# A change to a kernel

A Trainium2 kernel in raw Bass. Each change is traced through the code before it is run; then its result is given, and at the end why.

## The inputs

From the reference program:

~~~python
D_MODEL = 1024
BATCH = 1
SEQ = 256
DEPTH = 2
CTX_LEN = 256
GRID_W = 64
HEAD_DIM = D_MODEL // 16
N_FOURIER_GROUPS = 4
N_NA_HEADS = 4
N_GLA_HEADS = 4
N_GQA_HEADS = 4
N_GQA_KV_HEADS = 2
GQA_GROUP = N_GQA_HEADS // N_GQA_KV_HEADS
GLA_DK = HEAD_DIM // 2
GLA_DV = HEAD_DIM
GLA_GATE_RANK = 16
GLA_TAU = 16.0
GLA_CHUNK = 64
NA_ROWS = 8
NA_COLS = 16
Q_BLOCK = 128
D_FF = 256 * ((8 * D_MODEL // 3 + 255) // 256)
ROPE_THETA = 10000.0
EPS = 1e-6
N_MOD = 9
W_FOURIER = N_FOURIER_GROUPS * HEAD_DIM
W_NA = N_NA_HEADS * HEAD_DIM
W_GLA = N_GLA_HEADS * GLA_DV
W_GQA = N_GQA_HEADS * HEAD_DIM
D_MIX = W_FOURIER + W_NA + W_GLA + W_GQA
D_IN = sum(w for _, w in IN_LAYOUT)
N_META = 16
MIX_WIDTH = D_MODEL
FOX_WIDTH = MIX_WIDTH // 2
RET_WIDTH = MIX_WIDTH - FOX_WIDTH
FOX_HEAD_DIM = 64
FOX_HEADS = FOX_WIDTH // FOX_HEAD_DIM
RET_HEADS = 4
RET_HEAD_DIM = RET_WIDTH // RET_HEADS
D_FF_2 = -(-8 * D_MODEL // (3 * 256)) * 256
BLOCK_Q = 128
RET_CHUNK = 128
def setup_inputs(seed=0):
    out = dict(first_inputs(seed))
    for name, value in second_inputs(seed + 1).items():
        if name != "x":
            out[name + "_2"] = value
    return out
def setup_inputs(seed=0):
    import zlib
    import numpy as np
    out = dict(_drawn_inputs(seed))
    spreads = {}
    factors = {'na_q_norm': 8.0,
     'na_k_norm': 8.0,
     'na_rpb': 8.0,
     'gla_b_gate_f': 7.765,
     'gla_b_gate_b': 7.277,
     'gqa_q_norm': 8.0,
     'gqa_k_norm': 8.0,
     'ret_gn_2': 4.833,
     'ffn_norm_2': 2.835,
     'final_norm_2': 2.667}
    for name, (base, spread) in spreads.items():
        noise = np.random.default_rng([zlib.crc32(name.encode()), seed]).standard_normal(out[name].shape)
        drawn = base * np.exp(spread * noise) if base else spread * noise
        out[name] = jnp.asarray(drawn.astype(out[name].dtype))
    for name, factor in factors.items():
        out[name] = (out[name] * factor).astype(out[name].dtype)
    return out
~~~

## The kernel

This version passes the check below. Parts that the changes do not touch are left out, as marked.

~~~python
import itertools
import math
from contextlib import ExitStack
import numpy as np
import concourse.bass as bass
import concourse.mybir as mybir
F32 = mybir.dt.float32
F32R = mybir.dt.float32r
I32 = mybir.dt.int32
ALU = mybir.AluOpType
ACT = mybir.ActivationFunctionType
AX = mybir.AxisListType
P = 128
# ... lines 14 to 17 left out
N1 = NX + NZ
# ... lines 19 to 81 left out
C_ONES64, C_IDENT, C_PERM64 = (P * i + 2 for i in range(1, 4))
C_COS1 = 4 * P + 2
C_SIN1 = C_COS1 + SEQ
CONSTS = C_SIN1 + SEQ
# ... lines 86 to 162 left out
def build(nc, A, old=None):
    ev = Events(*(old or (None, None)))
    ctx = ExitStack()
    with ctx:
        top = [nc.sbuf_base + (-nc.sbuf_base) % 64]
        def sb(name, cols, dt=F32, over=None):
            if over is None:
                over = top[0] = -(-top[0] // 64) * 64
                top[0] += cols * mybir.dt.size(dt)
            place_of[name] = over
            return nc.alloc_sbuf_tensor_at(name, [P, cols], dt, offset=over)[:, :]
        place_of = {}
        def sem(name):
            return ctx.enter_context(nc.semaphore(name))
        def made(name, *key, by=1, frees=None, unit=None):
            if name not in ev.sems:
                ev.sems[name] = sem(name)
            ev.count[name] = ev.count.get(name, 0) + by
            ev.table[(name, *key)] = (name, ev.count[name])
            if frees is not None:
                ev.table[("free",) + frees] = (name, ev.count[name])
            if unit is not None:
                ev.table[("unit_used", unit)] = (name, ev.count[name])
            return ev.sems[name], by
        def when(name, *key):
            if ev.counting:
                return high_parts, 1
            family, value = ev.known[(name, *key)]
            if family not in ev.sems:
                ev.sems[family] = sem(family)
            return ev.sems[family], value
        def bank(*key):
            return psum[ev.bank_known.get(key, 0)]
        resid = sb("resid", KC * (META + N1)).rearrange("p (c n) -> p c n", c=KC)
        const = sb("const", CONSTS)
        small = sb("small", SMALL)
        eps_one = sb("eps_one", 2)
        ring = sb("ring", LOADED * UNIT).rearrange("p (s n) -> p s n", s=LOADED)
        low = sb("ring_low", LOADED * UNIT, F32R, over=place_of["ring"]).rearrange("p (s n) -> p s n", s=LOADED)
        high = sb("ring_high", SPLIT * UNIT, F32R)
        high_f = high.bitcast(F32).rearrange("p (s n) -> p s n", s=SPLIT)
        high = high.rearrange("p (s n) -> p s n", s=SPLIT)
        xr = sb("x_parts", 2 * KC * N1, F32R)
        xf = sb("x_place", 2 * KC * N1, F32, over=place_of["x_parts"])
# ... lines 207 to 211 left out
        hid_r = sb("hidden_parts", HID, F32R, over=top[0])
        arena = sb("arena", 15488)
        proj1 = arena[:, 0:NSLOT1 * N1].rearrange("p (c n) -> p c n", c=NSLOT1)
        parts1 = sb("mixed_parts", NSLOT1 * N1, F32R, over=place_of["arena"]).rearrange("p (c n) -> p c n", c=NSLOT1)
        v1 = arena[:, NSLOT1 * N1:NSLOT1 * N1 + 4 * NV1].rearrange("p (t n) -> p t n", t=4)
        parts2 = sb("mixed_parts2", NSLOT2 * N2, F32R, over=place_of["arena"]).rearrange("p (c n) -> p c n", c=NSLOT2)
# ... lines 218 to 223 left out
        neg_parts = sb("neg_parts", N2, F32R, over=place_of["arena"] + (13952 + 3 * N2) * 4)
        scaled = arena[:, 0:KC * N1].rearrange("p (c n) -> p c n", c=KC)
        first_mod = arena[:, KC * N1:KC * N1 + FIRST_SLOTS * 2 * KC * P].rearrange("p (s k n) -> p s k n", s=FIRST_SLOTS, k=KC)
        mod_flat = sb("mod_ring", MOD_RING * D)
# ... lines 228 to 233 left out
        csilu = sb("csilu", 2 * D).rearrange("p (s n) -> p s n", s=2)
        gla_s = sb("gla_scores", 2 * D, F32, over=place_of["csilu"]).rearrange("p (h t n) -> p h t n", h=4, t=4)
        junk = sb("mod_products", 2 * D, mybir.dt.bfloat16).rearrange("p (s n) -> p s n", s=2)
        khat_state = sb("khat_state", D, F32, over=place_of["mod_products"])
        khat = khat_state[:, 0:512].rearrange("p (t n) -> p t n", t=4)
        state = khat_state[:, 512:1024].rearrange("p (g n) -> p g n", g=2)
        mod = sb("mod", DEPTH * 2 * NMOD * KC).rearrange("p (l s n) -> p l s n", l=DEPTH, s=2)
        dft = sb("dft", DFT)
        masks = sb("masks", LEVELS * P, I32).rearrange("p (v n) -> p v n", v=LEVELS)
# ... lines 243 to 253 stand in the diff
        flog_w = narrow[:, N2:N2 + 8 * NARROW].rearrange("p (b n) -> p b n", b=8)
        shifted_by = sb("shifted_by", 4).rearrange("p (b n) -> p b n", b=2)
        v_sums = shifted_by.rearrange("p b n -> p (b n)")
        early_r = sb("early_parts", 2 * KC * (NX + 2), F32R, over=place_of["arena"] + 11264 * 4).rearrange(
            "p (k c n) -> p k c n", k=2, c=KC)
        stat = sb("softmax_stats", 4 * 8).rearrange("p (b e n) -> p b e n", b=2, e=2)
        c_cols = sb("c_cols", 2 * KC, over=place_of["softmax_stats"]).rearrange("p (c s) -> p c s", c=KC)
        one_hot = sb("one_hot", 8, F32R)
# ... lines 262 to 280 left out
        def cst(at, n=P, rows=P):
            return const[0:rows, at:at + n]
# ... lines 283 to 295 left out
        def after(tag):
# ... lines 297 to 303 left out
            if name == "ffn1":
                return [6, 7], both, META, ("mix1", l), (l, 3)
# ... lines 306 to 365 left out
        def first_pairs(l):
            out = []
            hi, lo = mix_parts(l)
            tm = ("mix1", l)
# ... lines 370 to 415 left out
        def norm_items(l):
            nq = N1 if l == 0 else NX
            return [(NAK, "nak", N1), (NAQ, "naq", nq), (NAK + 1, "nak", N1), (NAQ + 1, "naq", nq),
                    (GQAK, "gqak", N1), (GQAQ, "gqaq", nq), (GQAQ + 1, "gqaq", nq)]
        def root_first(l, k):
            return [i for i in means_at(l, k) if l == 1 and i == 3]
        def means_at(l, k):
            return [i for i, item in enumerate(norm_items(l)) if max(SLOT1[item[0]], 1) + 1 == k]
# ... lines 424 to 432 left out
        tile_keys = [(*pr["id"], j) for pr in every for j in range(len(pr["tiles"]))]
# ... lines 434 to 437 left out
        def _(sp):
            sp.dma_start(c_cols, A["c_cols"].rearrange("p (c s) -> p c s", c=KC)).then_inc(
                *made("c_cols_loaded", 0, by=16))
            sp.dma_start(const[:, 0:C_ONES64], A["consts"][:, 0:C_ONES64]).then_inc(*made("consts_loaded", 0, by=16))
# ... lines 442 to 454 left out
        def _(pool):
# ... lines 456 to 463 left out
            def norm(tag):
# ... lines 465 to 468 left out
                for g in groups_of(tag):
                    a, b = norm_cols(tag, g)
                    for c in range(1, KC, 2):
                        pool.wait_ge(*when("x_high" if isinstance(how[1], str) else "shifted", to, c, g))
                        pool.tensor_tensor(lo[:, c, a:b], scaled[:, c, a:b], hi[:, c, a:b].bitcast(F32),
                                           ALU.subtract).then_inc(*made("x_low_pool", to, c, g))
                        ev.table[("x_low", to, c, g)] = ev.table[("x_low_pool", to, c, g)]
            def hidden_low(tag, n, parts, l=None):
                hi, lo = hidden_parts(n, parts)
                nf = FC // parts
                for h in range(parts):
                    for f in range(nf):
                        pool.wait_ge(*when("hidden_high", tag, h, f))
                        pool.tensor_tensor(lo[:, f], fresh[:, f % 2, 0:n], hi[:, f].bitcast(F32),
                                           ALU.subtract).then_inc(*made("hidden_low", tag, h, f))
# ... lines 484 to 488 left out
            def gla_exponents(l, v, n):
# ... lines 490 to 500 left out
                pool.tensor_tensor(dq[:, :, 0, :], cv[:, :, 0, :], c_mid, ALU.subtract).then_inc(
                    *made("exponents", l, v, 0))
                pool.tensor_tensor(dq[:, :, 1, :], bv[:, :, 1, :], b_mid, ALU.subtract).then_inc(
                    *made("exponents", l, v, 1))
                pool.tensor_tensor(dk[:, :, 0, :], b_mid, bv[:, :, 0, :], ALU.subtract).then_inc(
                    *made("exponents", l, v, 2))
                pool.tensor_tensor(dk[:, :, 1, :], c_mid, cv[:, :, 1, :], ALU.subtract).then_inc(
# ... lines 508 to 512 left out
            def gla_levels(l):
# ... lines 514 to 516 left out
                pool.wait_ge(*when("projected", ("mix1", l), SLOT1[GLAK]))
                pool.wait_ge(*when("projected", ("mix1", l), SLOT1[GLAQ]))
# ... lines 519 to 523 left out
            def rope_cosines(l, i):
# ... lines 525 to 528 left out
                pool.tensor_tensor(fresh[:, 1, 0:N2], proj2[:, rope_slot(i), :], cst2(C_COS2, N2), ALU.mult).then_inc(
# ... lines 530 to 560 left out
            pool.dma_start(const[:, C_ONES64:CONSTS], A["consts"][:, C_ONES64:CONSTS]).then_inc(
# ... lines 562 to 600 left out
        def _(pe):
            taken = [0]
            bank_user = {}
            def take(*key):
                b = taken[0] % 8
                taken[0] += 1
                if b in bank_user:
                    pe.wait_ge(*when("free", *bank_user[b]))
                bank_user[b] = key
                ev.banks[key] = b
                return psum[b]
# ... lines 612 to 630 left out
            def mean_square(tag, g):
                a, b = norm_cols(tag, g)
                pe.wait_ge(*when("sumsq", *sum_key(tag, KC - 1, g)))
# ... lines 634 to 640 left out
            def gate_product(l, p, s):
# ... lines 642 to 646 left out
                if s == 0:
                    pe.wait_ge(*when("mod", l, 3))
                    shift = mod[:, l, :, 3 * KC:4 * KC].rearrange("p s c -> p c s")
                    narrow_product(take("gate_shift", l)[:, 0:2], narrow_raw(u), shift).then_inc(*made("gate_shift", l))
                else:
                    mm.then_inc(*made("proj", ("mix1", l), SLOT1[GATE], unit=u))
# ... lines 653 to 717 left out
            def start_units(tag, keys, xh, xl):
# ... lines 719 to 743 left out
                pe.matmul(means[:, NX:N1], cst(C_ONESD), sumsq[:, NX:N1], start=True, stop=True).then_inc(
# ... lines 745 to 756 left out
                pe.wait_ge(*when("consts_loaded_rest", 0))
# ... lines 758 to 762 left out
            def late_products(tag, h, nb, w, hi, lo, order):
# ... lines 764 to 770 left out
                for g, (a, b, _, _) in enumerate(groups):
                    for d in late:
                        p = take("down", tag, h, d, g)
# ... lines 774 to 790 left out
            def ffn(tag, n, parts, prev):
# ... lines 792 to 795 left out
                for h in range(parts):
                    for f in range(nf):
# ... lines 798 to 804 left out
                        for what in ("gate", "up")[h == 0 and f == 1 and begun(prev) > 2:]:
                            p = take(what, tag, h, f)
# ... lines 807 to 815 left out
                    for d in range(first_late(tag) if h == parts - 1 else KC):
                        p = take("down", tag, h, d)
# ... lines 818 to 832 left out
            def project(tag, plan, i, nx, n, src, vtemp, vtiles, prev=None, halfway=None):
                xh, xl = x_parts(nx)
                if i == 0:
                    first_units(tag, [("proj", tag, j) for j in range(begun(prev))], n, xh, xl, range(KC), prev,
                                [j for j in range(begun(prev)) if tag == ("mix1", 1) and not plan[j][3]])
                    return
                if i >= begun(prev):
                    w = weights()
                    p = take("proj", tag, i)
# ... lines 842 to 846 left out
                if i and plan[i - 1][0] == "V":
                    pe.wait_ge(*when("projected", tag, i - 1))
                    p = take("v_turned", tag, i - 1)
                    for t, (t0, tn) in enumerate(vtiles):
                        mm = pe.transpose(p[0:tn, t * P:(t + 1) * P], src[:, vtemp[i - 1], t0:t0 + tn], cst(C_IDENT))
                    mm.then_inc(*made("v_turned", tag, i - 1))
            def project_out(tag, xh, xl, n, order):
                begin = 3 if tag[0] == "out2" else 2
                first_units(tag, [("down", tag, 0, d) for d in range(begin)], n, xh, xl, order)
                for d in range(begin, first_late(tag)):
                    w = weights()
                    p = take("down", tag, 0, d)
# ... lines 859 to 862 left out
            def dft_features(l, s):
                s0 = s * NX
                for t in (1, 0):
                    p = take("dft_d", l, s, t)
# ... lines 867 to 873 left out
            def dft_tokens(l, s):
                p = take("dft_l", l, s)
                pe.wait_ge(*when("dft_ab_dve", l, s))
                pe.wait_ge(*when("dft_ab_act", l, s))
                for g in range(2):
                    for t in range(2):
                        at = C_DFTL + t * SEQ
                        mm = pe.matmul(p[:, g * SEQ:(g + 1) * SEQ], dft_ab[:, s, t, g * P:(g + 1) * P],
# ... lines 882 to 890 stand in the diff
                for ready in pr["ready"] if j == 0 else ():
                    pe.wait_ge(*when(*ready))
                ps = [take("scores", *pr["id"], j, e) for e in range(2)]
                if fox:
                    for e in range(2):
                        r = slice(HD * e, HD * e + 40)
                        h = 2 * pr["c"] + e
# ... lines 898 to 908 left out
            def turn(pr, j):
                _, nq, nk = pr["tiles"][j]
                b = tile_no[(*pr["id"], j)] % 2
                for e in range(2):
                    pe.wait_ge(*when("probs", *pr["id"], j, e))
                    p = take("turned", *pr["id"], j, e)
                    if pr["kind"] == "twin":
                        for t in range(2):
                            for kt in range(2):
                                mm = pe.transpose(p[:, kt * NZ + t * P:kt * NZ + (t + 1) * P],
                                                  probs[:, b, e, t * NZ + kt * P:t * NZ + (kt + 1) * P], cst(C_IDENT))
                    else:
                        for kt in range((nk + P - 1) // P):
                            rows = min(P, nk - kt * P)
                            mm = pe.transpose(p[0:rows, kt * P:kt * P + nq],
                                              probs[0:nq, b, e, kt * P:kt * P + rows], cst(C_IDENT, nq, nq))
                    mm.then_inc(*made("turned", *pr["id"], j, e))
            def values(pr):
# ... lines 927 to 929 left out
                p = take("attended", *pr["id"])
# ... lines 931 to 936 left out
            def gla_pairs(l, v):
                ntile = 4 if l == 0 else 2
                if v < 0:
                    pe.wait_ge(*when("projected", ("mix1", l), SLOT1[GLAQ]))
                    pe.wait_ge(*when("projected", ("mix1", l), SLOT1[GLAK]))
                else:
                    pe.wait_ge(*when("decayed", l, v))
                ps = [take("pairs", l, v, h) for h in range(4)]
# ... lines 945 to 957 left out
            def gla_khat(l):
                pe.wait_ge(*when("khat_t", l))
                p = take("khat", l)
                for g in range(2):
                    for t in range(2):
                        mm = pe.transpose(p[:, (2 * g + t) * P:(2 * g + t + 1) * P],
                                          act_out[:, 0, g * NZ + t * P:g * NZ + (t + 1) * P], cst(C_IDENT))
                mm.then_inc(*made("khat", l))
            def gla_state(l):
                pe.wait_ge(*when("khat_sb", l))
                for v in (GLAV, GLAV + P):
                    pe.wait_ge(*when("v_placed", ("mix1", l), VUNIT1[v]))
                p = take("state", l)
# ... lines 971 to 975 left out
            def gla_out(l, s, c):
                p = take("gla_out", l, s, c)
                pe.wait_ge(*when("v_placed", ("mix1", l), VUNIT1[GLAV + c * P]))
# ... lines 979 to 1003 left out
            def gates_in(l):
                pe.wait_ge(*when("wgate_loaded", 0))
                pe.wait_ge(*when("projected", ("mix1", l), SLOT1[GATE]))
# ... lines 1007 to 1012 left out
            def mixing(l, prev):
                tm = ("mix1", l)
                n = N1 if l == 0 else NX
                turns = first_tiles(l)
                for k in range(MIX_STEPS):
# ... lines 1018 to 1029 left out
                    for i in means_at(l, k - 1):
                        if i >= 4:
                            pe.wait_ge(*when("head_normed", tm, i))
# ... lines 1033 to 1097 left out
            for l in range(DEPTH):
                t1, tm, to, t2 = ("ffn1", l), ("mix1", l), ("out1", l), ("ffn2", l)
# ... lines 1100 to 1114 left out
        def _(act):
            split = [0, 0]
            def split_ahead(used):
                split[1] += used
                while split[0] < min(split[1] + SPLIT, len(SPLIT_UNITS)):
# ... lines 1120 to 1128 left out
                    act.activation(high[:, i % SPLIT], ring[:, u % LOADED], ACT.Copy).then_inc(high_parts, 1)
# ... lines 1130 to 1136 left out
            def square(tag, d, g, *ready):
# ... lines 1138 to 1142 left out
                if d >= 3:
                    act.wait_ge(*when("sumsq", *sum_key(tag, d - 2, g)))
# ... lines 1145 to 1152 left out
            def high_part(tag, out, c, n, whole, ready):
                act.wait_ge(*ready)
                act.activation(out[0][:, c, 0:n], whole, ACT.Copy).then_inc(*made("x_high", tag, c))
            def norm(tag, g, chunks):
# ... lines 1157 to 1160 left out
                for c in chunks:
                    act.wait_ge(*when("scaled", to, c, g))
                    if isinstance(m, str):
                        act.activation(hi[:, c, a:b], scaled[:, c, a:b], ACT.Copy).then_inc(*made("x_high", to, c, g))
# ... lines 1165 to 1172 left out
            def early_high(tag, d):
# ... lines 1174 to 1178 left out
                if to == ("ffn2", 1) and d == 0:
                    act.activation(hi[:, :, NX:NX + 2], mod[:, 1, 0, 6 * KC:7 * KC].unsqueeze(2).broadcast_to([P, KC, 2]), ACT.Copy).then_inc(
# ... lines 1181 to 1203 left out
            def half_out(tag, what, f):
# ... lines 1205 to 1208 left out
                act.activation(squares[:, f % 2, at:at + NX], bank(what, tag, 0, f)[:, NX:2 * NX], ACT.Copy).then_inc(
                    *made("half_out", what, f))
            def ffn(tag, n, parts):
# ... lines 1212 to 1215 left out
                for h in range(parts):
                    for f in range(nf + 1):
# ... lines 1218 to 1243 left out
                        if f >= 1:
                            act.wait_ge(*when("hidden", tag, h, f - 1))
                            act.activation(hh[:, f - 1], fresh[:, (f - 1) % 2, 0:n], ACT.Copy).then_inc(
# ... lines 1247 to 1265 left out
            def project(tag, plan, i, n, src, vtemp, l, used=1):
                kind, dst, width = plan[i][:3]
                if i and plan[i - 1][0] == "V" and (tag[0] == "b2" or (i - 1) % 2):
# ... lines 1269 to 1271 left out
                    if tag[0] == "mix1":
                        last = act.activation(v1[:, :, v0:v0 + P], p, ACT.Copy)
                    elif v0 < 512:
                        act.activation(v2[:, 0:2, v0:v0 + P], p[:, 0:2], ACT.Copy)
                        last = act.activation(v2[0:META, 2, v0:v0 + P], p[0:META, 2], ACT.Copy)
                    else:
                        for t, (_, tn) in enumerate(TILES2):
                            last = act.activation(v2[0:tn, t, v0:v0 + P], p[0:tn, t], ACT.Copy,
                                                  accum_out=v_sums[0:tn, t:t + 1])
                    last.then_inc(*made("v_placed_act", tag, i - 1, frees=("v_turned", tag, i - 1)))
                    if tag[0] == "mix1" or v0 < 512:
                        ev.table[("v_placed", tag, i - 1)] = ev.table[("v_placed_act", tag, i - 1)]
                if tag[0] == "mix1" and dst == GATE:
# ... lines 1285 to 1290 left out
                if on_act(tag, i):
                    act.wait_ge(*when("proj", tag, i))
                    p = bank("proj", tag, i)
                    func, scale = ACT.Copy, 1.0
                    if kind == "V":
                        dst, width = vtemp[i], P
                    else:
                        scale = 32 ** -0.5 if dst == GLAQ else 1.0
                        func = ACT.Silu if GLAR <= dst < GLAR + 2 else ACT.Copy
# ... lines 1300 to 1306 left out
            def head_square(tag, i, ready, x, n):
                act.wait_ge(*ready)
                if i >= 2:
                    act.wait_ge(*when("head_mean", tag, i - 2))
                act.activation(squares[:, i % 2, 0:n], x, ACT.Square).then_inc(*made("head_squares", tag, i))
            def head_root(tag, i, n):
                act.wait_ge(*when("head_mean", tag, i))
                p = bank("head_mean", tag, i)
                if i >= 2:
                    act.wait_ge(*when("head_normed", tag, i - 2))
                inverse_root(rstd[:, i % 2], p, n, (tag, i), ("head_mean", tag, i))
# ... lines 1318 to 1323 stand in the diff
                no = tile_no[key]
                for e in range(2):
                    st = stat[0:nq, no % 2, e]
                    act.wait_ge(*when("row_max", *key, e))
                    if no >= 2:
                        act.wait_ge(*when("turned", *tile_keys[no - 2], e))
                    out = probs[0:nq, no % 2, e]
# ... lines 1331 to 1348 left out
            def turned(pr, j):
# ... lines 1350 to 1354 left out
                for e in range(2):
                    act.wait_ge(*when("turned", *key, e))
                    if pr["kind"] == "twin":
                        p = bank("turned", *key, e).rearrange("p (k n) -> p k n", k=2)
                        last = act.activation(probs_t[:, e, 0:2, 0:NZ], p, ACT.Copy)
                    else:
                        p = bank("turned", *key, e).rearrange("p (k n) -> p k n", k=4)
                        full = nk // P
                        last = act.activation(probs_t[:, e, 0:full, q0:q0 + nq], p[:, 0:full, 0:nq], ACT.Copy)
                        if nk % P:
                            last = act.activation(probs_t[0:nk % P, e, full, q0:q0 + nq],
                                                  p[0:nk % P, full, 0:nq], ACT.Copy)
                    last.then_inc(*made("probs_t", *key, e, frees=("turned", *key, e)))
                ev.table[("probs_t", *key)] = ev.table[("probs_t", *key, 1)]
            def mixed_high(pr):
                act.wait_ge(*when("attended", *pr["id"]))
                act.activation(pr["hi"], bank("attended", *pr["id"])[:, pr["cols"][0]:pr["cols"][1]], ACT.Copy).then_inc(
# ... lines 1372 to 1389 left out
            def gla_squares(l, n):
                for i in range(2):
                    head_square(("gla", l), i, when("gla_out_sb", l, 1 - l, i), proj1[:, GLAQ + i, 0:n], n)
            def mixing(l):
                tm = ("mix1", l)
                n = N1 if l == 0 else NX
                turns = first_tiles(l)
                for k in range(MIX_STEPS):
                    if k == LEVEL_STEP + 2:
                        act.wait_ge(*when("khat", l))
                        p = bank("khat", l)
                        act.activation(khat, p.rearrange("p (t n) -> p t n", t=4), ACT.Copy).then_inc(
                            *made("khat_sb", l, frees=("khat", l)))
                    if k == VUNIT1[GLAV + P] + 3:
                        act.wait_ge(*when("state", l))
                        p = bank("state", l)
                        act.activation(state, p.rearrange("p (g n) -> p g n", g=2), ACT.Copy).then_inc(
# ... lines 1407 to 1411 left out
                    for i in means_at(l, k):
# ... lines 1413 to 1422 left out
                    if k == LEVEL_STEP:
                        for h in range(4):
                            act.wait_ge(*when("pairs", l, -1, h))
                            p = bank("pairs", l, -1, h)
                            act.activation(gla_s[:, h, 0:n // P], p[:, 0:n].rearrange("p (t n) -> p t n", n=P), ACT.Copy,
# ... lines 1428 to 1430 left out
                    if k == LEVEL_STEP + LEVELS + 1:
                        act.wait_ge(*when("pairs", l, LEVELS, 3))
                        for h in range(4):
                            p = bank("pairs", l, LEVELS, h)
                            act.activation(cross[:, h, 0:n // P], p[:, 0:n].rearrange("p (t n) -> p t n", n=P),
                                           ACT.Copy).then_inc(*made("gla_cross", l, h, frees=("pairs", l, LEVELS, h)))
# ... lines 1437 to 1450 left out
                    if k == len(PROJ1):
                        if l == 1:
                            gla_squares(l, n)
                        for s in range(2 - l):
# ... lines 1455 to 1457 left out
                            act.activation(out, p[:, :, 1], ACT.Copy).then_inc(*made("dft_sines", l, s))
                            act.wait_ge(*when("dft_sines", l, s))
                            act.activation(out[0:1], p[0:1, :, 0], ACT.Copy).then_inc(
                                *made("dft_ab_act", l, s, frees=("dft_d", l, s, 1)))
                    if k == len(PROJ1) + 1:
# ... lines 1463 to 1465 left out
                        for s in range(2 - l):
# ... lines 1467 to 1470 left out
                            act.activation(hi[:, 0:2, s * NX:(s + 1) * NX],
                                           bank("dft_l", l, s).rearrange("p (g n) -> p g n", g=2), ACT.Copy).then_inc(
# ... lines 1473 to 1483 left out
            def ret_high(l, h):
                n = N2 if l == 0 else NX
                act.wait_ge(*when("mix_ret", l, h))
                act.activation(parts2[:, RK + h, N2 - n:N2], proj2[:, RQ + h, N2 - n:N2], ACT.Copy).then_inc(
                    *made("x_high", ("out2", l), 4 + h))
            def second_mixing(l):
                tp = ("b2", l)
                tiles = fox_tiles(l)
                for k in range(FOX_STEPS):
# ... lines 1493 to 1515 left out
                    if k == SLOT2[FLOG] + 1:
                        act.wait_ge(*when("forget_steps", "negc", l))
                        act.wait_ge(*when("neg_cleared", l))
                        for e in range(2):
                            r = HD * e
                            act.activation(neg_parts[r:r + 8], negc[0:8, 2, :], ACT.Copy).then_inc(
                                *made("forget_act", "neg_high", l, e))
            def ret_leave(l, h):
# ... lines 1524 to 1527 left out
                act.activation(squares[:, h % 2, 0:N2], p[:, 0:N2], ACT.Square).then_inc(*made("ret_squares", l, h))
                act.activation(proj2[:, RQ + h, :], p[:, 0:N2], ACT.Copy).then_inc(
# ... lines 1530 to 1536 left out
            def first_rows(c):
# ... lines 1538 to 1540 left out
                act.activation(fresh[:, c % 2, 0:2 * P], bank("first_rows", c)[:, 0:2 * P], ACT.Copy).then_inc(
# ... lines 1542 to 1575 left out
            for l in range(DEPTH):
                t1, tm, to, t2 = ("ffn1", l), ("mix1", l), ("out1", l), ("ffn2", l)
# ... lines 1578 to 1605 left out
        def _(dve):
            split = [0, 0]
            def split_ahead(used):
                split[1] += used
                while split[0] < min(split[1] + SPLIT, len(SPLIT_UNITS)):
# ... lines 1611 to 1614 left out
                    dve.tensor_tensor(low[:, u % LOADED], ring[:, u % LOADED], high_f[:, i % SPLIT],
                                      ALU.subtract).then_inc(low_parts, 1)
# ... lines 1617 to 1642 left out
            def sum_squares(tag, d, g):
# ... lines 1644 to 1647 left out
                if d >= 2:
                    dve.wait_ge(*when("sumsq", *sum_key(tag, d - 1, g)))
                dve.tensor_tensor(sumsq[:, a:b], sumsq[:, a:b], squares[:, d % 2, a:b], ALU.add).then_inc(
# ... lines 1651 to 1654 left out
            def low_part(tag, out, c, n, whole):
                dve.wait_ge(*when("x_high", tag, c))
                dve.tensor_tensor(out[1][:, c, 0:n], whole, out[0][:, c, 0:n].bitcast(F32),
                                  ALU.subtract).then_inc(*made("x_low_dve", tag, c))
                ev.table[("x_low", tag, c)] = ev.table[("x_low_dve", tag, c)]
            def norm(tag, g, chunks):
# ... lines 1661 to 1668 left out
                for c in chunks:
# ... lines 1670 to 1672 left out
                    if c % 2:
                        e = c - 1
                        dve.wait_ge(*when("x_high", to, e, g))
# ... lines 1676 to 1682 left out
                        last.then_inc(*made("x_low_dve", to, e, g))
# ... lines 1684 to 1692 left out
            def ffn(tag, n, parts, l=None, before=None):
                nf = FC // parts
                late = tag in SCALED_LATE
                for f in range(parts * nf):
# ... lines 1697 to 1741 left out
                    else:
                        dve.tensor_tensor(fresh[:, g % 2, 0:n], act_out[:, g % 2, 0:n], p[:, 0:n], ALU.mult).then_inc(
# ... lines 1744 to 1749 left out
            def early_low(tag, d):
# ... lines 1751 to 1758 left out
                dve.wait_ge(*when("x_high", to, d, 0))
                dve.scalar_tensor_tensor(lo[:, d, a:b], resid[:, d, base + a:base + b], gains(to, how, d),
                                         hi[:, d, a:b].bitcast(F32), ALU.mult, ALU.subtract).then_inc(
# ... lines 1762 to 1837 left out
            def project(tag, plan, i, n, src, vtemp, tile=None, between=None, heads=(), items=(), rotated=()):
                kind, dst, width = plan[i][:3]
                if i == 0 and tag[0] == "mix1":
                    split_ahead(1)
                if i and plan[i - 1][0] == "V" and tag[0] == "mix1" and (i - 1) % 2 == 0:
# ... lines 1843 to 1845 left out
                    if tag[0] == "mix1":
# ... lines 1847 to 1852 left out
                if tag == ("mix1", 1) and plan[i][1] == GQAK:
                    gate = True
                elif not on_act(tag, i):
# ... lines 1856 to 1859 left out
                    if tag[0] == "b2":
                        scale = HD ** -0.5 if kind == "T" and FQ <= dst < FQ + 4 else 1.0
                        out = fresh[:, 0, 0:N2] if dst == FLOG else src[0:width, dst, 0:n]
# ... lines 1863 to 1876 left out
                    elif kind == "T" and FOUR <= dst < FOUR + 2:
# ... lines 1878 to 1885 left out
                        dve.tensor_tensor(x[:, :, P + 1:SEQ], y[:, :, P - 1:0:-1], x[:, :, P + 1:SEQ],
                                          ALU.subtract).then_inc(
# ... lines 1888 to 1902 left out
                if tag == ("mix1", 1) and i + 1 == SLOT1[GQAK]:
# ... lines 1904 to 1907 left out
                for item in rotated:
                    rope_sin(tag, item - 4, cst(C_SIN1, NX), NX)
                if dst != FLOG and (i or tag[0] != "mix1"):
                    split_ahead(1)
            def head_norm(tag, i, x, gain, n, *ready):
                dve.wait_ge(*when("rstd", (tag, i)))
                dve.wait_ge(*when(*ready))
                dve.scalar_tensor_tensor(x, x, gain, rstd[:, i % 2, 0:n], ALU.mult, ALU.mult).then_inc(
                    *made("head_normed", tag, i))
            def qk_norm(l, i):
# ... lines 1918 to 1923 stand in the diff
                    dve.wait_ge(*when("roped", tag, i - 1))
                dve.tensor_tensor(fresh[:, 0, 0:n], bank("rotated", tag, i)[:, 0:n], sin, ALU.mult).then_inc(
                    *made("rope_sin", tag, i, frees=("rotated", tag, i)))
            def rope_halves(l, i):
                tp = ("b2", l)
                dve.wait_ge(*when("projected", tp, SLOT2[rope_slot(i)]))
                if i >= 1:
                    dve.wait_ge(*when("roped", tp, i - 1))
                x, sin = proj2[:, rope_slot(i), :], cst2(C_SIN2, N2)
                for out, r in ((slice(0, HD), slice(HD, P)), (slice(HD, P), slice(0, HD))):
                    last = dve.tensor_tensor(fresh[out, 0, 0:N2], x[r], sin[r], ALU.mult)
                last.then_inc(*made("rope_sin", tp, i))
            def rope_sum(tp, i):
# ... lines 1937 to 1939 left out
                dve.tensor_tensor(x, fresh[:, 0, 0:N2], fresh[:, 1, 0:N2], ALU.add).then_inc(*made("roped", tp, i))
            def rope(tag, i, x, cos, n, *ready):
                dve.wait_ge(*when(*ready))
                dve.tensor_tensor(fresh[:, 1, 0:n], x, cos, ALU.mult).then_inc(*made("rope_cos", tag, i))
                dve.wait_ge(*when("rope_cos", tag, i))
                dve.tensor_tensor(x, fresh[:, 0, 0:n], fresh[:, 1, 0:n], ALU.add).then_inc(*made("roped", tag, i))
# ... lines 1946 to 2009 left out
            def mixed_low(pr):
                dve.wait_ge(*when("mixed_high", *pr["id"]))
                dve.tensor_tensor(pr["lo"], bank("attended", *pr["id"])[:, pr["cols"][0]:pr["cols"][1]],
                                  pr["hi"].bitcast(F32),
                                  ALU.subtract).then_inc(*made("mixed_low", *pr["id"], frees=("attended", *pr["id"])))
# ... lines 2015 to 2026 left out
            def gla_sums(l, g):
                y, e = decay[:, 1, g], decay[:, 0, g]
                dve.wait_ge(*when("gate_ln", l, g))
                dve.scalar_tensor_tensor(e, y, 0.0, e, ALU.min, ALU.subtract).then_inc(*made("gate_steps", "log_gate", l, g))
# ... lines 2031 to 2040 left out
            def gla_z(l):
                dve.wait_ge(*when("gate_sums", l, 1, 1))
                for g, edge in ((0, N1 - 1), (1, NX)):
                    dve.tensor_scalar(act_out[:, 0, g * NZ:(g + 1) * NZ], gates[:, g, NX:N1], gates[:, g, edge:edge + 1],
                                      -1.0, ALU.subtract, ALU.mult).then_inc(*made("z_exponents", l, g))
            def gla_ends(l):
                dve.wait_ge(*when("projected", ("mix1", l), SLOT1[GLAQ]))
                dve.wait_ge(*when("projected", ("mix1", l), SLOT1[GLAK]))
# ... lines 2049 to 2059 left out
            def mixing(l):
                tm, to = ("mix1", l), ("out1", l)
# ... lines 2062 to 2064 left out
                for k in range(MIX_STEPS):
                    if k + 1 in turns:
                        maxima(*turns[k + 1])
                    for i in means_at(l, k - 1):
                        if i not in root_first(l, k - 1):
                            qk_norm(l, i)
                    for i in means_at(l, k - 2):
                        if i >= 4:
                            rope(tm, i - 4, proj1[:, rope_items[i - 4], 0:NX], cst(C_COS1, NX), NX, "head_normed", tm, i)
# ... lines 2074 to 2081 left out
                    if LEVEL_STEP + 1 <= k < LEVEL_STEP + LEVELS + 1:
                        v = k - LEVEL_STEP - 1
                        dve.wait_ge(*when("masks_loaded", 0))
                        for h in range(4):
                            dve.wait_ge(*when("pairs", l, v, h))
                            p = bank("pairs", l, v, h)
                            dve.wait_ge(*(when("gla_scores", l, v - 1, h) if v else when("gla_first", l, h)))
# ... lines 2089 to 2094 stand in the diff
                    elif k + 1 in turns:
                        normalise(*turns[k + 1])
                    if k == 6:
                        gla_z(l)
                    if k == LEVEL_STEP - 1:
                        gla_ends(l)
                    if k == LEVEL_STEP + LEVELS:
# ... lines 2102 to 2114 left out
                    if k == len(PROJ1) + 1:
                        hi, lo = x_parts(N1)
                        for s in range(2 - l):
# ... lines 2118 to 2121 left out
                            dve.tensor_tensor(lo[:, 0:2, at], bank("dft_l", l, s).rearrange("p (g n) -> p g n", g=2),
                                              hi[:, 0:2, at].bitcast(F32), ALU.subtract).then_inc(
# ... lines 2124 to 2128 left out
            def gla_finish(l):
                n = N1 if l == 0 else NX
                for c in range(2):
                    x = proj1[:, GLAQ + c, 0:n]
                    head_norm(("gla", l), c, x, scalar1(l, "gla"), n, "gla_out_sb", l, 1 - l, c)
                    dve.wait_ge(*when("head_normed", ("gla", l), c))
# ... lines 2135 to 2140 left out
            def ret_low(l, h):
                n = N2 if l == 0 else NX
                to, at = ("out2", l), slice(N2 - n, N2)
                dve.wait_ge(*when("x_high", to, 4 + h))
                dve.tensor_tensor(parts2[:, RQ + h, at], proj2[:, RQ + h, at], parts2[:, RK + h, at].bitcast(F32),
                                  ALU.subtract).then_inc(*made("x_low_dve", to, 4 + h))
                ev.table[("x_low", to, 4 + h)] = ev.table[("x_low_dve", to, 4 + h)]
# ... lines 2148 to 2174 left out
            def forget_gates(l, k):
# ... lines 2176 to 2186 left out
                if k == SLOT2[FLOG] + 1:
                    dve.wait_ge(*when("forget_act", "ln", l))
                    dve.scalar_tensor_tensor(e, y, 0.0, e, ALU.min, ALU.subtract).then_inc(*made("forget_steps", "flog_log", l))
                    dve.wait_ge(*when("forget_steps", "flog_log", l))
                    dve.tensor_tensor_scan(negc[0:8, 2, :], eps_one[0:8, 1:2].broadcast_to([8, N2]), e, 0.0,
                                           ALU.mult, ALU.subtract).then_inc(*made("forget_steps", "negc", l))
                    sums = negc[0:8, 2, :]
            def forget_rest(l):
# ... lines 2195 to 2197 left out
                for e in range(2):
                    r = HD * e
                    dve.tensor_tensor(neg_parts[r + 32:r + 40], sums, neg_parts[0:8].bitcast(F32),
                                      ALU.subtract).then_inc(*made("neg_parts", l, e))
# ... lines 2202 to 2255 left out
            def first_low(c):
                to = ("ffn1", 0)
                hi, lo = parts_for(to)
                for g in range(2):
                    a, b = norm_cols(("start",), g)
                    dve.wait_ge(*when("x_high", to, c, g))
                    dve.scalar_tensor_tensor(lo[:, c, a:b], scaled[:, c, a:b], mod[:, 0, g, c:c + 1],
                                             hi[:, c, a:b].bitcast(F32), ALU.add, ALU.subtract).then_inc(
                                                 *made("x_low_dve", to, c, g))
                    ev.table[("x_low", to, c, g)] = ev.table[("x_low_dve", to, c, g)]
            for g in range(2):
# ... lines 2267 to 2274 left out
                dve.tensor_tensor(sumsq[:, a:b], scaled[:, 0, a:b], scaled[:, 1, a:b], ALU.add).then_inc(
# ... lines 2276 to 2279 left out
            first_scaled(0)
            first_low(0)
            split_ahead(1)
            for c in range(1, KC):
                first_shift_scale(c)
                first_scaled(c)
                first_low(c)
# ... lines 2287 to 2292 stand in the diff
                        *made("gain_scaled", l, name))
            dve.wait_ge(*when("gain_scaled", DEPTH - 1, "gqaq"))
            for l in range(DEPTH):
                t1, tm, to, t2 = ("ffn1", l), ("mix1", l), ("out1", l), ("ffn2", l)
                n = N1 if l == 0 else NX
                streams = BOTH if l == 0 else ONLY_X
                for h in ffn(t1, N1, 2, 0 if l == 0 else None):
                    residual(t1, l, 2, BOTH, h, FC // 2, h == 1, 0 if l == 0 else None)
# ... lines 2301 to 2340 left out
def swap_heads(w, at, axis):
    idx = np.arange(w.shape[axis])
    idx[at:at + 4 * HD] = at + np.concatenate([np.arange(HD) + HD * h for h in (0, 2, 1, 3)])
    return np.take(w, idx, axis)
# ... lines 2345 to 2431 left out
~~~

## The check

Each version is built for the chip and then run in the instruction-level simulator with its race detector on. The run must end, and the outputs must be finite and agree with the reference within bounds. A version can fail by a data race, a semaphore race, a deadlock, NaN or inf, wrong values, a read of memory that it has not written, or a refusal by the build. The simulator fills memory that was never written with NaN and refuses most reads of bytes that still belong to an earlier tile. The race detector takes semaphore waits and drains, with what follows from them, as order. Queue order serves between TensorE's matmuls and transposes, except in the row-tile case below; on another engine it does not order a compute instruction's write after an earlier compute instruction's read, whatever the distance. It also counts as data races, when nothing orders them, two engines on one PSUM bank and 32-partition quadrant, reads included; two matmuls from different row tiles of one tiling mode into one bank and quadrant; and two Pool instructions in which different Q7 cores both read or both write the same 16 partitions, the cores being counted from each operand's start partition. A wait on an engine's compute instruction covers its earlier compute instructions. Most reads of SBUF or PSUM bytes last written under another tensor's name are refused, padding included.

## Change 1, to the kernel above

~~~diff
--- before.py
+++ after.py
@@ -243,11 +243,17 @@
         wgate = sb("wgate", DEPTH * 2 * P).rearrange("p (l n) -> p l n", l=DEPTH)
         squares = sb("squares", 2 * N1).rearrange("p (b n) -> p b n", b=2)
         sumsq = sb("sumsq", N1)
+        squares_low = sb("squares_low", 2 * N1, F32R, over=place_of["squares"]).rearrange("p (b n) -> p b n", b=2)
+        ones64 = sb("ones64", 2 + P, F32R, over=place_of["const"] + 4 * (C_ONES64 - 2))[:, 2:2 + P]
+        square_high = sb("square_high", N1, F32R, over=place_of["sumsq"])
         rstd = sb("rstd", 2 * N1).rearrange("p (b n) -> p b n", b=2)
         act_out = sb("act_out", 2 * N1).rearrange("p (b n) -> p b n", b=2)
         c_wide = act_out[:, 0, 0:KC * 32].rearrange("p (c n) -> p c n", c=KC)
         fresh = sb("fresh", 2 * N1).rearrange("p (b n) -> p b n", b=2)
         zeros = fresh[:, 1, NX:N1]
+        square_high1 = sb("square_high1", N1, F32R, over=place_of["fresh"] + 4 * N1)
+        def square_high_of(i):
+            return square_high1 if i == 1 else square_high
         narrow = sb("narrow", N2 + 8 * NARROW)
         row_scale = narrow[:, 0:N2]
         gate_w = narrow[:, 16:16 + 16 * NARROW].rearrange("p (s b n) -> p s b n", s=2, b=8)
@@ -882,9 +888,17 @@
                                        dft[:, at:at + SEQ], start=(t == 0), stop=(t == 1))
                 mm.then_inc(*made("dft_l", l, s))
             def head_mean(tag, i, n):
-                pe.wait_ge(*when("head_squares", tag, i))
-                pe.matmul(take("head_mean", tag, i)[:, 0:n], cst(C_ONES64),
-                          squares[:, i % 2, 0:n], start=True, stop=True).then_inc(*made("head_mean", tag, i))
+                if tag[0] == "gla":
+                    pe.wait_ge(*when("head_squares", tag, i))
+                    pe.matmul(take("head_mean", tag, i)[:, 0:n], ones64.bitcast(F32),
+                              squares[:, i % 2, 0:n], start=True, stop=True).then_inc(*made("head_mean", tag, i))
+                    return
+                p = take("head_mean", tag, i)
+                pe.wait_ge(*when("ones64"))
+                pe.wait_ge(*when("x_low_dve", tag, "head", i))
+                pe.matmul(p[:, 0:n], ones64, square_high_of(i)[:, 0:n], start=True, stop=False)
+                pe.matmul(p[:, 0:n], ones64, squares_low[:, i % 2, 0:n], start=False, stop=True).then_inc(
+                    *made("head_mean", tag, i))
             def scores(pr, j):
                 q0, nq, nk = pr["tiles"][j]
                 fox = pr["kind"] == "fox"
@@ -1318,6 +1332,11 @@
             def qk_square(l, i):
                 tm, (slot, _, n) = ("mix1", l), norm_items(l)[i]
                 head_square(tm, i, when("projected", tm, SLOT1[slot]), proj1[:, slot, 0:n], n)
+                if i >= 2:
+                    act.wait_ge(*when("head_mean", tm, i - 1 if i > 2 else 0))
+                act.wait_ge(*when("head_squares", tm, i))
+                act.activation(square_high_of(i)[:, 0:n], squares[:, i % 2, 0:n], ACT.Copy).then_inc(
+                    *made("x_high", tm, "head", i))
             def exps(pr, j):
                 q0, nq, nk = pr["tiles"][j]
                 key = (*pr["id"], j)
@@ -1918,6 +1937,12 @@
                 slot, gain, n = norm_items(l)[i]
                 head_norm(("mix1", l), i, proj1[:, slot, 0:n], scalar1(l, gain), n, "projected", ("mix1", l),
                           SLOT1[slot])
+            def square_low(l, i):
+                tm, n = ("mix1", l), norm_items(l)[i][2]
+                dve.wait_ge(*when("x_high", tm, "head", i))
+                dve.tensor_tensor(squares_low[:, i % 2, 0:n], squares[:, i % 2, 0:n],
+                                  square_high_of(i)[:, 0:n].bitcast(F32), ALU.subtract).then_inc(
+                                      *made("x_low_dve", tm, "head", i))
             def rope_sin(tag, i, sin, n):
                 dve.wait_ge(*when("rotated", tag, i))
                 if i >= 1:
@@ -2089,6 +2114,8 @@
                             dve.copy_predicated(gla_s[:, h, 0:ntile], masks[:, v:v + 1].broadcast_to([P, ntile, P]),
                                                 p[:, 0:n].rearrange("p (t n) -> p t n", n=P)).then_inc(
                                                     *made("gla_scores", l, v, h, frees=("pairs", l, v, h)))
+                    for i in means_at(l, k):
+                        square_low(l, i)
                     if k < len(PROJ1):
                         project(tm, PROJ1, k, width1(l, PROJ1[k]), proj1, VTEMP1, turns.get(k + 1),
                                 items=root_first(l, k), rotated=[i for i in means_at(l, k - 1) if i >= 4])
@@ -2287,6 +2314,8 @@
                 if c == 1:
                     split_ahead(1)
             split_ahead(1)
+            dve.wait_ge(*when("consts_loaded_rest", 0))
+            dve.tensor_copy(ones64, cst(C_ONES64)).then_inc(*made("ones64"))
             for l in range(DEPTH):
                 for name in ("naq", "gqaq"):
                     dve.tensor_scalar(scalar1(l, name), scalar1(l, name), HD ** -0.5, None, ALU.mult).then_inc(
~~~

### Trace

1. The diff, hunk by hunk.
- Allocation: four float32r aliases, no new space. `squares_low` lies over `squares`, `ones64` over `const` at the `C_ONES64` block, `square_high` over `sumsq`, `square_high1` over `fresh` at byte `4 * N1`, which is `fresh[:, 1]`. `square_high_of(i)` picks `square_high1` for i == 1 only.
- PE `head_mean`: the "gla" tag keeps one matmul but reads `ones64.bitcast(F32)`. Other tags issue two accumulating matmuls into one bank, waiting on `ones64` and `x_low_dve (tag, "head", i)`.
- ACT `qk_square`: a new wait on `head_mean`, a self-wait on `head_squares`, a Copy into `square_high_of(i)`, an increment of `x_high`.
- DVE `square_low`: waits on `x_high`, writes `squares_low[:, i % 2]` in place over `squares[:, i % 2]`, increments `x_low_dve`.
- DVE `mixing`: calls `square_low` for `means_at(l, k)` before `project` of step k.
- DVE start: waits on `consts_loaded_rest`, copies `cst(C_ONES64)` to `ones64`, increments the new semaphore `ones64`.

2. Geometry of `ones64`. `C_ONES64, C_IDENT, C_PERM64 = P*i + 2` gives 130, 258, 386. The alias starts at byte 4 × 128 = 512 past `const`, which is 64-aligned. The slice `[2:130]` covers const columns 130 to 257. `C_IDENT` starts at 258, so the copy touches nothing else. Columns 128 and 129 are never written under the new name.

3. Who writes and reads `ones64`? The Pool DMA writes `const[:, C_ONES64:CONSTS]` and the DVE copy waits on `consts_loaded_rest`. The copy is an exact in-place overlap, so each element lands on its own address. PE waits `when("ones64")` in the mix1 branch; the gla branch follows mix1 means on PE and inherits that wait. After the copy the bytes belong to the name `ones64`, and a read through `cst(C_ONES64)` would be refused. The printed reader was replaced; other readers, if any, are in left-out lines. Both matmul operands are float32r in the new branch and float32 in the gla branch, so the types match.

4. Is `head_mean` called with tags other than "gla" and "mix1"? Such a tag would wait on an `x_low_dve` key never made. The printed callers of `head_square` use ("gla", l) and ("mix1", l); `ret_leave` squares on its own. The PE call sites are left out.

5. Reuse of `square_high` across items. Items 0, 2, 3, 4, 5, 6 share it; item 1 has its own buffer.
- i = 0: first write in the layer.
- i = 1: writes `square_high1`, no conflict with item 0.
- i = 2: waits `head_mean 0`, the last reader of `square_high`.
- i = 3: waits `head_mean 2`. i = 6: waits `head_mean 5`.
The DVE read of `square_high` in `square_low(i-1)` precedes `x_low_dve`, which PE waits on before `head_mean(i-1)`. That chain orders both readers before the overwrite.

6. Reuse of `squares[:, i % 2]`. `square_low(i)` reads it after `x_high`, which the ACT Copy increments after its own read of the same bytes. PE then reads it as `squares_low`. The next ACT Square into that slot, item i+2, has `act.wait_ge(*when("head_mean", tag, i - 2))`, and `head_mean` now rides on the second matmul, the one that reads `squares_low`. Item 1 of layer 1 has n = NX, so it writes and reads 256 columns consistently. Later users rewrite `squares` under its own name before reading.

7. Can the new waits form a cycle? `means_at` puts item i at step `max(SLOT1, 1) + 1`. The special buffer for i == 1 fits items 0 and 1 both landing at k = 2, and neither waits on `head_mean`. For i ≥ 3, ACT at step k waits on `head_mean(i-1)`. That needs `square_low(i-1)` at an earlier DVE step, which needs `x_high(i-1)` from the same step of ACT. All edges point backwards if items 2 to 6 sit at distinct rising steps. `SLOT1` is left out. On DVE, `square_low(i)` at step k needs `projected(SLOT1[slot])` from step k-1 or earlier, so DVE does not wait on its own future. PE now waits on DVE step k for `head_mean`; DVE work before `square_low` in step k is `maxima(turns[k+1])` and `qk_norm` of step k-1 items. Whether `maxima` needs a PE instruction placed after `head_mean` depends on lines 1018 to 1029, which are left out. The printed lines show no cycle.

8. `square_high` over `sumsq`: is the write ordered after the last `sumsq` reader? PE `mean_square` reads `sumsq` for the norm in front of mix1. That norm feeds the x parts, those feed the projection, and ACT's Copy follows `projected`. For layer 1, `first_units` has a special list for ("mix1", 1) and `project` has a `gate` branch, which suggests early-begun projections scaled late; the scale still comes from the mean square before `projected` is made. In the other direction, the next writer of `sumsq` is the out1 residual, which depends on mixed outputs that follow `head_normed`, hence `head_mean`. The printed `dve.tensor_tensor(sumsq, sumsq, squares, add)` reads `sumsq`; the first-chunk write (d = 0 or 1) is left out, and the wait `if d >= 2` fits a fresh start at each norm.

9. `square_high1` over `fresh[:, 1]`: who else uses those bytes?
- FFN: `fresh[:, g % 2]` is written by DVE and read by ACT and Pool (`hidden_low`). Those reads precede the down products, the residual and the norm, so they precede `projected` of mix1.
- `rope` writes `fresh[:, 1, 0:NX]` for item 4 after `head_normed 4`, which follows `head_mean 4` and so, by PE order, `head_mean 1`. It writes under the name `fresh` before reading.
- `zeros = fresh[:, 1, NX:N1]`, printed directly above the new alias. Item 1 is `(NAQ, "naq", nq)` with `nq = N1 if l == 0 else NX`. In layer 0 the Copy writes `square_high1[:, 0:N1]`, all of `fresh[:, 1]`, including columns NX to N1, which are `zeros`. In layer 1 it writes 0:NX and spares them.
Does a reader of `zeros` come after the layer-0 Copy with the clear before it? If so the read meets bytes last written as `square_high1` and is refused. If the clear falls during mixing, it has no wait on `head_mean 1` in the diff and could race. The FFN of layer 0 with n = N1 also fills `fresh[:, 1, 0:N1]`, so `zeros` must be cleared after an FFN or be used before the first one. Every line that writes or reads `zeros` is left out. A use in layer 1 only, where the Copy spares columns NX to N1, would be untouched, but the printed lines do not decide this.

10. Semaphore counts. `x_high` gains increments from ACT only and `x_low_dve` from DVE only, each through `made`, so the table renumbers all waits. `ones64` is one more semaphore with one increment. PSUM takes are unchanged in number and order; `start=True` on the first matmul and `start=False` on the second form one group in one bank.

11. Values. High plus low reproduces the squares as in the other hi/lo splits, and the constant block of 1/64-type values is a power of two.

12. Weighing. No printed line gives a certain fault. The riskiest new accesses are the layer-0 write over `zeros`, whose users are left out, and the overwrite of `square_high`, closed by `act.wait_ge(*when("head_mean", tm, i - 1 if i > 2 else 0))`. Possible faults rank as a refused read of `zeros` or `C_ONES64` first, a race on `fresh[:, 1]` second, a PE/DVE cycle third. The printed lines favour a pass.

Verdict before the run: it passes the check (chance of passing: 60 in 100).

### Result

The version passed the check. It also gave the right result on a Trainium2 chip.

## Why change 1 passed

A near version read memory that it had not written, or went out of bounds:

~~~text
RuntimeError: Attempt to read data for sbuf tensor const_50 (id: 7) accessed memory that's potentially conflicting with
  - ones64_75 (line 173, 
~~~

From that version to this one:

~~~diff
--- before.py
+++ after.py
@@ -891,5 +891,5 @@
                 if tag[0] == "gla":
                     pe.wait_ge(*when("head_squares", tag, i))
-                    pe.matmul(take("head_mean", tag, i)[:, 0:n], cst(C_ONES64),
+                    pe.matmul(take("head_mean", tag, i)[:, 0:n], ones64.bitcast(F32),
                               squares[:, i % 2, 0:n], start=True, stop=True).then_inc(*made("head_mean", tag, i))
                     return
~~~

The easiest place to break was the alias `ones64`, laid over const columns 130 to 257, the `C_ONES64` block. After `dve.tensor_copy(ones64, cst(C_ONES64))` those bytes were last written under the name `ones64`. The rule comes from the check: most reads of SBUF or PSUM bytes last written under another tensor's name are refused. So every later matmul that reads that block must read through `ones64`.

The "gla" branch of `head_mean` still needs a float32 operand, and it reads `ones64.bitcast(F32)`. The near version read `cst(C_ONES64)` there, and its message names that pair: a read of `const_50` conflicting with `ones64_75`. Before the change, `cst(C_ONES64)` was safe because the Pool DMA into `const[:, C_ONES64:CONSTS]` was the last writer. The copy itself may read `cst(C_ONES64)`, since it follows `consts_loaded_rest` and is the first write under the new name.

The refusal concerns names. The near version on a chip: not run. It would likely read the same values, if the constant survives the float32r copy unchanged.

The shared `square_high` holds through `act.wait_ge(*when("head_mean", tm, i - 1 if i > 2 else 0))`: item 2 waits on mean 0, item 3 on mean 2, item 6 on mean 5.

The trace in hindsight. Step 3 decided it: it stated that a read through `cst(C_ONES64)` would be refused after the copy and saw that the printed reader had been replaced. One sentence of step 7 is false: it lists only `maxima` and `qk_norm` as the DVE work before `square_low` in a step, but the printed `mixing` also has `rope` for items of step k-2 and the level loop, which waits on PE's `pairs`, before it. The no-cycle argument left those waits out.

Steps 4, 7, 8 and 9 rested on left-out lines: the callers of `head_mean`, `SLOT1`, the first write of `sumsq`, the users of `zeros`. Step 11 guessed "1/64-type values"; the constants are not printed.

The pass settles, for the checker, that no other read of `cst(C_ONES64)` follows the copy, that `zeros` meets no refused read or race, and that the new waits form no cycle.

To carry over. When a change writes bytes under a new alias, here `ones64` over `const`, list every later reader of those bytes, including branches whose arithmetic is unchanged, and check that each reads through the alias or after a rewrite under its own name.
